# A change to a kernel

A Trainium2 kernel in Tile. Each change is traced through the code before it is run; then its result is given, and at the end why.

## The inputs

From the reference program:

~~~python
D_MODEL = 1024
BATCH = 1
SEQ = 512
DEPTH = 1
MIX_WIDTH = D_MODEL
GDN_HEAD_DIM = 128
GDN_WIDTH = MIX_WIDTH // 2
GDN_HEADS = GDN_WIDTH // GDN_HEAD_DIM
GDN_CONV = 4
GDN_CHUNK = 64
MOBA_HEAD_DIM = 128
MOBA_WIDTH = MIX_WIDTH - GDN_WIDTH
MOBA_HEADS = MOBA_WIDTH // MOBA_HEAD_DIM
MOBA_BLOCK = 256
MOBA_TOPK = 3
MOBA_Q_CHUNK = 16
ROPE_THETA = 500000.0
ROPE_DIMS = MOBA_HEAD_DIM // 4
D_FF = 4 * D_MODEL
PLE_DIM = 256
RMS_EPS = 1e-6
IN_PROJ = 4 * GDN_WIDTH + 2 * GDN_HEADS + 3 * MOBA_WIDTH
IN_SPLITS = (GDN_WIDTH, 2 * GDN_WIDTH, 3 * GDN_WIDTH, 4 * GDN_WIDTH,
             4 * GDN_WIDTH + GDN_HEADS, 4 * GDN_WIDTH + 2 * GDN_HEADS,
             4 * GDN_WIDTH + 2 * GDN_HEADS + MOBA_WIDTH,
             4 * GDN_WIDTH + 2 * GDN_HEADS + 2 * MOBA_WIDTH)
kernel_name = "hybrid_gdn_moba_parallel_block"
_drawn_inputs = setup_inputs
def setup_inputs(seed: int = 0) -> dict:
    key = jax.random.key(seed)
    ks = jax.random.split(key, 18)
    f32 = jnp.float32
    def nrm(k, shape, scale):
        return jax.random.normal(k, shape, f32) * scale
    dt = jnp.exp(jax.random.uniform(ks[5], (DEPTH, GDN_HEADS), f32, math.log(1e-3), math.log(1e-1)))
    return {
        "x": nrm(ks[0], (BATCH, SEQ, D_MODEL), 1.0),
        "p": nrm(ks[1], (DEPTH, BATCH, SEQ, PLE_DIM), 1.0),
        "w_in": nrm(ks[2], (DEPTH, D_MODEL, IN_PROJ), D_MODEL ** -0.5),
        "conv_w": nrm(ks[3], (DEPTH, GDN_CONV, 3 * GDN_WIDTH), GDN_CONV ** -0.5),
        "a_log": jnp.log(jax.random.uniform(ks[4], (DEPTH, GDN_HEADS), f32, 1.0, 16.0)),
        "dt_bias": dt + jnp.log(-jnp.expm1(-dt)),
        "gdn_norm_w": 1.0 + nrm(ks[6], (DEPTH, GDN_HEAD_DIM), 0.02),
        "w_out": nrm(ks[7], (DEPTH, MIX_WIDTH, D_MODEL), MIX_WIDTH ** -0.5),
        "attn_pre_norm": 1.0 + nrm(ks[8], (DEPTH, D_MODEL), 0.02),
        "attn_post_norm": 1.0 + nrm(ks[9], (DEPTH, D_MODEL), 0.02),
        "mlp_pre_norm": 1.0 + nrm(ks[10], (DEPTH, D_MODEL), 0.02),
        "mlp_post_norm": 1.0 + nrm(ks[11], (DEPTH, D_MODEL), 0.02),
        "w_up": nrm(ks[12], (DEPTH, D_MODEL, D_FF), D_MODEL ** -0.5),
        "w_down": nrm(ks[13], (DEPTH, D_FF, D_MODEL), D_FF ** -0.5),
        "w_ple": nrm(ks[14], (DEPTH, PLE_DIM, D_MODEL), PLE_DIM ** -0.5),
        "w_ple_gate": nrm(ks[15], (DEPTH, D_MODEL, D_MODEL), D_MODEL ** -0.5),
    }
def setup_inputs(seed=0):
    import zlib
    import numpy as np
    out = dict(_drawn_inputs(seed))
    spreads = {}
    factors = {'gdn_norm_w': 10.845,
     'attn_post_norm': 10.621,
     'mlp_pre_norm': 14.76,
     'mlp_post_norm': 18.533}
    for name, (base, spread) in spreads.items():
        noise = np.random.default_rng([zlib.crc32(name.encode()), seed]).standard_normal(out[name].shape)
        drawn = base * np.exp(spread * noise) if base else spread * noise
        out[name] = __import__('jax').numpy.asarray(drawn.astype(out[name].dtype))
    for name, factor in factors.items():
        out[name] = (out[name] * factor).astype(out[name].dtype)
    return out
~~~

## The kernel

This version passes the check below.

~~~python
from contextlib import ExitStack
import numpy as np
import concourse.bass as bass
import concourse.tile as tile
from concourse import mybir
from concourse._compat import with_exitstack
F32 = mybir.dt.float32
F32R = mybir.dt.float32r
AF = mybir.ActivationFunctionType
ALU = mybir.AluOpType
AX = mybir.AxisListType.X
P = 128
T = 512
NT = T // P
D = 1024
KT = D // P
H = 4
DH = 128
FF = 4096
PLE = 256
EPS = 1e-6
ATT_SCALE = DH ** -0.5
C_Z = 1536
C_BA = 2048
C_MV = 2056
C_MQ = 2568
C_MK = 3080
BLK = 32
LVL = (32, 64)
K_ID = 0
K_TRI = 128
K_ONE = 256
K_LVL = 384
K_NEG = K_LVL + len(LVL) * 128
K_NGT = K_NEG + 128
K_END = K_NGT + 128
def constants():
    r = np.arange(P)
    c = np.zeros((P, K_END), np.float32)
    c[:, K_ID:K_ID + P] = np.eye(P)
    c[:, K_TRI:K_TRI + P] = r[:, None] <= r[None, :]
    c[:, K_ONE:K_ONE + P] = 1.0
    low = lambda s: (r[:, None] // (2 * s) == r[None, :] // (2 * s)) & (r[:, None] // s % 2 == 1) & (r[None, :] // s % 2 == 0)
    for i, s in enumerate(LVL):
        c[:, K_LVL + i * P:K_LVL + (i + 1) * P] = low(s)
    c[:, K_NEG:K_NEG + P] = np.where(r[None, :] > r[:, None], -3.0e38, 0.0)
    c[:, K_NGT:K_NGT + P] = np.where(r[None, :] < r[:, None], -3.0e38, 0.0)
    return c
def rope():
    inv = np.float32(500000.0) ** (-np.arange(16, dtype=np.float32) * np.float32(2.0 / 32))
    ang = np.arange(T, dtype=np.float32)[None, :] * inv[:, None].astype(np.float32)
    cos, sin = np.cos(ang), np.sin(ang)
    return np.concatenate([np.tile(np.concatenate([cos, cos]), (H, 1)), np.tile(np.concatenate([-sin, sin]), (H, 1))], 1)
@with_exitstack
def hybrid_layer(ctx: ExitStack, tc: tile.TileContext, x, p, w_in, w_out, w_up, w_down, w_ple, w_gate,
                 norms, small, consts, rot, out):
    nc = tc.nc
    PS = bass.MemoryType.PSUM
    cp = ctx.enter_context(tc.tile_pool(name="cp", bufs=1))
    wp = ctx.enter_context(tc.tile_pool(name="wp", bufs=1))
    act = ctx.enter_context(tc.tile_pool(name="act", bufs=1))
    ph2 = ExitStack()
    ps = ctx.enter_context(tc.tile_pool(name="ps", bufs=1, space=PS))
    def pmm(name):
        return ps.tile([P, 512], F32, tag="mm", bufs=2, name=name)
    def ptr(name):
        return ps.tile([P, 512], F32, tag="tr", bufs=2, name=name)
    def plv(name):
        return ps.tile([P, 512], F32, tag="lv", bufs=2, name=name)
    def pmo(name):
        return ps.tile([P, 512], F32, tag="mo", bufs=2, name=name)
    turn_no = [0]
    def pany(name):
        turn_no[0] += 1
        return (pmm, plv, pmo)[turn_no[0] % 3](name)
    def j4(ap):
        return ap.rearrange("p (j c) -> p j c", j=4)
    def bc(ap):
        return ap[:, None, :].to_broadcast([P, 4, ap.shape[-1]])
    def col(ap):
        return ap[:, :, None].to_broadcast([P, ap.shape[1], P])
    ph1 = ExitStack()
    e = ph1.enter_context(tc.tile_pool(name="e", bufs=1))
    kc = cp.tile([P, K_END], F32, name="kc")
    sm = cp.tile([P, 57], F32, name="sm")
    nw0 = e.tile([P, D], F32, name="nw0")
    x_h = [e.tile([P, D], F32, tag="x", bufs=4, name=f"x{t}") for t in range(NT)]
    load_x = lambda t: nc.sync.dma_start(x_h[t], x[t * P:(t + 1) * P, :])
    p_in = e.tile([P, NT, PLE], F32, name="p_in")
    nc.sync.dma_start(kc[:, K_ID:K_ID + P], consts[:, K_ID:K_ID + P])
    nc.sync.dma_start(p_in, p.rearrange("(t q) c -> q t c", q=P))
    warm = cp.tile([P, 1], F32, name="warm")
    nc.vector.memset(warm, 0.0)
    nc.scalar.activation(warm, warm, AF.Square)
    ident = kc[:, K_ID:K_ID + P]
    tri = kc[:, K_TRI:K_TRI + P]
    ones = kc[:, K_ONE:K_ONE + P]
    lvl = [kc[:, K_LVL + i * P:K_LVL + (i + 1) * P] for i in range(len(LVL))]
    neg = kc[:, K_NEG:K_NEG + P]
    ngt = kc[:, K_NGT:K_NGT + P]
    conv_w = sm[:, 0:48].rearrange("p (f i) -> p f i", i=4)
    gnorm = sm[:, 48:49]
    alog = sm[:, 49:53]
    dtb = sm[:, 53:57]
    half = cp.tile([P, 16], F32, name="half")
    nc.gpsimd.memset(half, -0.5)
    root = cp.tile([P, 4], F32, name="root")
    nc.gpsimd.memset(root, 0.5)
    def rsqrt(dst, ss, scale, n, eps=EPS):
        nc.gpsimd.tensor_scalar(dst, ss, scale, eps, op0=ALU.mult, op1=ALU.add)
        nc.gpsimd.tensor_tensor(dst, dst, half[:, :n], op=ALU.pow)
    more, loads = None, []
    def load_w(src, k0, nk, cols, name):
        n = nk * cols
        raw = wp.tile([P, 1040], F32, tag="raw", bufs=3, name=f"{name}_r")
        own = more and len(loads) % 8 > 3
        loads.append(name)
        hi = (more if own else wp).tile([P, 1040], F32R, tag="hi", bufs=4, name=f"{name}_h")
        lo = (more if own else wp).tile([P, 1040], F32R, tag="lo", bufs=4, name=f"{name}_l")
        nc.sync.dma_start(raw[:, :n].rearrange("p (k c) -> p k c", k=nk),
                          src[k0 * P:(k0 + nk) * P, :].rearrange("(k p) c -> p k c", p=P))
        nc.scalar.copy(hi[:, :n], raw[:, :n])
        nc.vector.tensor_sub(lo[:, :n], raw[:, :n], hi[:, :n].bitcast(F32))
        return (hi[:, :n].rearrange("p (k c) -> p k c", k=nk), lo[:, :n].rearrange("p (k c) -> p k c", k=nk))
    def load_chunk(src, cols, name, nk=KT):
        per = min(nk, 1024 // cols if cols <= 512 else 2)
        got = []
        for k0 in range(0, nk, per):
            hi, lo = load_w(src, k0, per, cols, f"{name}_{k0}")
            got += [(hi[:, i, :], lo[:, i, :]) for i in range(per)]
        return got
    def load_rows(src, name, order):
        got = {}
        for k0 in order:
            hi, lo = load_w(src, k0, 2, 512, f"{name}_{k0}")
            for i in range(2):
                got[k0 + i] = (hi[:, i, :], lo[:, i, :])
        return got
    def mm3(dst, l, r, start, stop, w_right=False):
        nc.tensor.matmul(dst, l[0], r[0], start=start, stop=False)
        ops = [(l[0], r[1]), (l[1], r[0])]
        for i, (a, b) in enumerate(ops[::-1] if w_right else ops):
            nc.tensor.matmul(dst, a, b, start=False, stop=stop and i == 1)
    def split_act(name, tag):
        return (act.tile([P, 512], F32R, tag=tag, bufs=16, name=f"{name}h"),
                act.tile([P, 512], F32R, tag=tag, bufs=16, name=f"{name}l"))
    def split_big(name):
        return (act.tile([P, KT, T], F32R, tag="Ah", bufs=1, name=f"{name}h"),
                act.tile([P, KT, T], F32R, tag="Al", bufs=1, name=f"{name}l"))
    def put_split(dst, src):
        nc.scalar.copy(dst[0], src)
        nc.vector.tensor_sub(dst[1], src, dst[0].bitcast(F32))
    def transpose_in(u, dst, t, name):
        for q in range(2):
            pt = ptr(f"{name}{t}_{q}")
            for i in range(4):
                k = 4 * q + i
                nc.tensor.transpose(pt[:, i * P:(i + 1) * P], u[:, k * P:(k + 1) * P], ident)
            s = (slice(None), slice(4 * q, 4 * q + 4), slice(t * P, (t + 1) * P))
            put_split((dst[0][s], dst[1][s]), j4(pt))
    uT = split_big("uT")
    dr = ctx.enter_context(tc.tile_pool(name="dr", bufs=1, space=bass.MemoryType.DRAM))
    hf = lambda i: slice(i * 512, (i + 1) * 512)
    wl = [load_chunk(w_ple[:, hf(i)], 512, f"wl{i}", nk=2) for i in range(2)]
    load_x(0)
    nc.sync.dma_start(nw0, norms[0:1, :].to_broadcast([P, D]))
    wv = []
    for t in range(NT):
        wv += load_chunk(w_in[t * 256:(t + 1) * 256, C_BA:C_BA + 520], 520, f"wv{t}", nk=2)
        if t == 0:
            load_x(1)
        if t == 1:
            load_x(2)
            load_x(3)
    nc.sync.dma_start(sm, small)
    nc.sync.dma_start(kc[:, P:], consts[:, P:])
    tk = lambda t: slice(t * P, (t + 1) * P)
    ple = dr.tile([2, T, 512], F32, name="ple")
    pT = [e.tile([P, 2, T], F32R, name=n) for n in ("pTh", "pTl")]
    for t in range(NT):
        pt = ptr(f"ppt{t}")
        for k in range(2):
            nc.tensor.transpose(pt[:, tk(k)], p_in[:, t, tk(k)], ident)
        put_split((pT[0][:, :, tk(t)], pT[1][:, :, tk(t)]), pt[:, 0:2 * P].rearrange("p (k c) -> p k c", k=2))
    def embed(i):
        for t in range(NT):
            pt = pany(f"pl{i}_{t}")
            for k in range(2):
                mm3(pt, (pT[0][:, k, tk(t)], pT[1][:, k, tk(t)]), wl[i][k], k == 0, k == 1, True)
            s = e.tile([P, 512], F32, tag="pl", bufs=8, name=f"pls{i}_{t}")
            (nc.vector.tensor_copy if t % 2 else nc.scalar.copy)(s, pt)
            nc.sync.dma_start(ple[i, tk(t), :], s)
    for t in range(NT):
        ss = e.tile([P, 1], F32, tag="s1", bufs=4, name=f"ss{t}")
        u = e.tile([P, D], F32, tag="u", bufs=2, name=f"u{t}")
        nc.scalar.activation(u, x_h[t], AF.Square, accum_out=ss)
        r = e.tile([P, 1], F32, tag="r1", bufs=4, name=f"r{t}")
        rsqrt(r, ss, 1.0 / D, 1)
        nc.vector.scalar_tensor_tensor(u, x_h[t], r, nw0, op0=ALU.mult, op1=ALU.mult)
        transpose_in(u, uT, t, "ut")
    for i in range(2):
        embed(i)
    ph1.close()
    g = ph2.enter_context(tc.tile_pool(name="g", bufs=1, reuse_waits="tile"))
    ba = g.tile([P, NT, 8], F32, name="ba")
    mov = g.tile([P, NT, 512], F32, name="mov")
    for t in range(NT):
        pts = []
        for a in (0, 260):
            pt = pany(f"wv{t}_{a}")
            for k in range(KT):
                mm3(pt[:, :260], (uT[0][:, k, tk(t)], uT[1][:, k, tk(t)]), (wv[k][0][:, a:a + 260], wv[k][1][:, a:a + 260]),
                    k == 0, k == KT - 1, True)
            pts.append(pt)
        nc.vector.tensor_copy(ba[:, t, :], pts[0][:, 0:8])
        nc.scalar.copy(mov[:, t, 0:252], pts[0][:, 8:260])
        nc.scalar.copy(mov[:, t, 252:512], pts[1][:, 0:260])
    n16 = lambda name: g.tile([P, H, NT], F32, name=name)
    beta, gg, e1, e2, zz, pp = (n16(n) for n in ("beta", "gg", "e1", "e2", "zz", "pp"))
    ba_t = ba.rearrange("p t c -> p c t")
    nc.scalar.activation(e1, ba_t[:, 0:4, :], AF.Exp, scale=-1.0)
    nc.vector.tensor_scalar_add(e1, e1, 1.0)
    nc.vector.reciprocal(beta, e1)
    dtb4 = dtb[:, :, None].to_broadcast([P, H, NT])
    nc.vector.tensor_add(gg, ba_t[:, 4:8, :], dtb4)
    nc.vector.scalar_tensor_tensor(e1, gg, -1.0, gg, op0=ALU.mult, op1=ALU.max)
    nc.scalar.activation(e1, e1, AF.Exp, scale=-1.0)
    nc.vector.tensor_scalar_add(e2, e1, 2.0)
    nc.vector.reciprocal(e2, e2)
    nc.vector.tensor_mul(e1, e1, e2)
    nc.vector.tensor_mul(zz, e1, e1)
    nc.vector.tensor_scalar(pp, zz, 1.0 / 17, None, op0=ALU.mult)
    for c in (15, 13, 11, 9, 7, 5, 3, 1):
        nc.vector.scalar_tensor_tensor(pp, pp, 1.0 / c, zz if c > 1 else e1, op0=ALU.add, op1=ALU.mult)
    nc.vector.tensor_scalar(gg, gg, 0.0, 0.5, op0=ALU.max, op1=ALU.mult)
    nc.vector.tensor_add(pp, pp, gg)
    ea = g.tile([P, H], F32, name="ea")
    nc.scalar.activation(ea, alog, AF.Exp)
    nc.vector.tensor_scalar_mul(ea, ea, -2.0)
    gpad = g.tile([P, P], F32, name="gpad")
    nc.gpsimd.memset(gpad, 0.0)
    nc.vector.tensor_mul(gpad[:, 0:16].rearrange("p (h t) -> p h t", h=H), pp, ea[:, :, None].to_broadcast([P, H, NT]))
    def proj_conv(c, h, y):
        f = c * 4 + h
        w = load_chunk(w_in[:, f * P:(f + 1) * P], P, f"w{c}{h}")
        pm = pmm(f"pc{c}{h}")
        for k in range(KT):
            mm3(pm, w[k], (uT[0][:, k, :], uT[1][:, k, :]), k == 0, k == KT - 1)
        nc.scalar.activation(y, pm, AF.Copy, scale=conv_w[:, f, 3:4])
        for i in (1, 2, 3):
            nc.vector.scalar_tensor_tensor(y[:, i:], pm[:, :T - i], conv_w[:, f, 3 - i:4 - i], y[:, i:],
                                           op0=ALU.mult, op1=ALU.add)
        th = g.tile([P, T], F32, tag="F", bufs=3, name=f"th{c}{h}")
        nc.scalar.activation(th, y, AF.Tanh, scale=0.5)
        nc.vector.scalar_tensor_tensor(y, th, 1.0, y, op0=ALU.add, op1=ALU.mult)
    def turned(src, name):
        pt = ptr(name)
        for j in range(4):
            nc.tensor.transpose(pt[:, tk(j)], src[:, tk(j)], ident)
        return pt
    def sumsq(src, dst, name):
        for j in range(4):
            jk = g.tile([P, P], F32, tag="junk", bufs=2, name=f"{name}{j}")
            nc.scalar.activation(jk, src[:, tk(j)], AF.Square, accum_out=dst[:, j:j + 1])
    small4 = lambda name: g.tile([P, 4], F32, name=name)
    XX = [g.tile([P, 16, P], F32, tag="X", bufs=2, name=n) for n in ("XT", "X")]
    for x_ in XX:
        nc.gpsimd.memset(x_, 0.0)
    scr = dr.tile([16, 4, BLK, BLK], F32, name="scr")
    scx = dr.tile([2, 16, 4, BLK, BLK], F32, name="scx")
    gc, gl, eg, dk, neg_eg = (g.tile([P, 16], F32, name=n) for n in ("gc", "gl", "eg", "dk", "neg_eg"))
    hs = lambda h: slice(4 * h, 4 * h + 4)
    E = []
    def decays():
        pg = plv("pgc")
        nc.tensor.matmul(pg[:, 0:P], tri, gpad, start=True, stop=True)
        nc.tensor.matmul(pg[:, P:2 * P], ones, gpad, start=True, stop=True)
        nc.vector.tensor_copy(gc, pg[:, 0:16])
        nc.vector.tensor_copy(gl, pg[:, P:P + 16])
        nc.vector.tensor_sub(dk, gl, gc)
        nc.scalar.activation(dk, dk, AF.Exp)
        nc.scalar.activation(eg, gc, AF.Exp)
        nc.scalar.activation(gl, gl, AF.Exp)
        nc.vector.tensor_scalar_mul(neg_eg, eg, -1.0)
        for h in range(H):
            pG = plv(f"pG{h}")
            for j in range(4):
                nc.tensor.transpose(pG[:, tk(j)], gc[:, 4 * h + j:4 * h + j + 1].to_broadcast([P, P]), ident)
            Eh = act.tile([P, 4, P], F32, tag="B", bufs=16, name=f"E{h}")
            for j in range(4):
                nc.vector.scalar_tensor_tensor(Eh[:, j, :], pG[:, tk(j)], gc[:, 4 * h + j:4 * h + j + 1], ngt,
                                               op0=ALU.subtract, op1=ALU.add)
            nc.scalar.activation(Eh, Eh, AF.Exp)
            E.append(Eh)
    kF, kd, NTt, rho, irt = [], [], [], [], []
    def key_head(h):
        kf = kF[h]
        pkk = plv(f"pkk{h}")
        for j in range(4):
            nc.tensor.matmul(pkk[:, tk(j)], kf[:, tk(j)], kf[:, tk(j)], start=True, stop=True)
        pk = turned(kf, f"ptk{h}")
        ss, rh, ir = (small4(f"{n}{h}") for n in ("ssk", "rho", "irt"))
        sumsq(pk, ss, f"jk{h}")
        nc.vector.tensor_scalar_add(ss, ss, 4 * EPS)
        nc.vector.reciprocal(rh, ss)
        nc.vector.tensor_mul(rh, rh, beta[:, h, :])
        nc.gpsimd.tensor_tensor(ir, ss, root, op=ALU.pow)
        nc.gpsimd.tensor_scalar(ir, ir, 0.5, None, op0=ALU.mult)
        rho.append(rh)
        irt.append(ir)
        nt = act.tile([P, 4, P], F32, tag="B", bufs=16, name=f"NT{h}")
        for j in range(4):
            nc.vector.scalar_tensor_tensor(nt[:, j, :], pkk[:, tk(j)], rh[:, j:j + 1], E[h][:, j, :],
                                           op0=ALU.mult, op1=ALU.mult)
        NTt.append(nt)
        for b in range(4):
            s = slice(b * BLK, (b + 1) * BLK)
            nc.sync.dma_start(scr[hs(h), b].rearrange("j r c -> r j c"), nt[s, :, s])
        kdh = g.tile([P, 4, P], F32, tag="kd", bufs=4, name=f"kd{h}")
        nc.vector.tensor_mul(kdh, j4(pk), col(dk[:, hs(h)]))
        kd.append(kdh)
    for h in range(H):
        kF.append(g.tile([P, T], F32, tag="kF", bufs=4, name=f"kF{h}"))
        proj_conv(1, h, kF[h])
        if h == 1:
            decays()
            key_head(0)
        if h:
            key_head(h)
    M = g.tile([64, 2, BLK, BLK], F32, tag="M", bufs=1, name="M")
    N_, V_ = M[:, 0], M[:, 1]
    flat = lambda ap: ap.rearrange("p r c -> p (r c)")
    nc.gpsimd.memset(flat(V_), 0.0)
    nc.gpsimd.memset(flat(V_)[:, ::BLK + 1], 1.0)
    nc.sync.dma_start(flat(N_), scr.rearrange("u b r c -> (u b) (r c)"))
    for k in range(BLK - 1):
        a, b = k + 1, BLK - 1 - k
        tm = g.tile([64, a, b], F32, tag="tm", bufs=2, name=f"tm{k}")
        nc.vector.tensor_mul(tm, V_[:, :a, k:k + 1].to_broadcast([64, a, b]), N_[:, k:k + 1, a:].to_broadcast([64, a, b]))
        nc.vector.tensor_sub(V_[:, :a, a:], V_[:, :a, a:], tm)
    nc.sync.dma_start(scx[0].rearrange("u b r c -> (u b) (r c)"), flat(V_))
    nc.scalar.copy(N_.rearrange("p r c -> p c r"), V_)
    nc.sync.dma_start(scx[1].rearrange("u b r c -> (u b) (r c)"), flat(N_))
    for i in (1, 0):
        for b in range(4):
            s = slice(b * BLK, (b + 1) * BLK)
            nc.sync.dma_start(XX[i][s, :, s], scx[i, :, b].rearrange("u r c -> r u c"))
    u0, mixT = [], {}
    def gdn_head(h):
        qf = g.tile([P, T], F32, tag="qF", bufs=2, name=f"qF{h}")
        proj_conv(0, h, qf)
        pkq = ptr(f"pkq{h}")
        for j in range(4):
            nc.tensor.matmul(pkq[:, tk(j)], kF[h][:, tk(j)], qf[:, tk(j)], start=True, stop=True)
        at = g.tile([P, 4, P], F32, tag="AT", bufs=2, name=f"AT{h}")
        nc.vector.tensor_mul(at, j4(pkq), E[h])
        pq = turned(qf, f"ptq{h}")
        ss, rq = small4(f"ssq{h}"), small4(f"rq{h}")
        sumsq(pq, ss, f"jq{h}")
        rsqrt(rq, ss, 1.0, 4, 4 * EPS)
        nc.gpsimd.tensor_scalar(rq, rq, ATT_SCALE, None, op0=ALU.mult)
        vf = g.tile([P, T], F32, tag="F", bufs=3, name=f"vF{h}")
        proj_conv(2, h, vf)
        pv = turned(vf, f"pv{h}")
        u = g.tile([P, 4, P], F32, tag="u0", bufs=4, name=f"u{h}")
        nc.vector.tensor_mul(u, j4(pv), col(irt[h]))
        u0.append(u)
        def scan():
            S = None
            for j in range(4):
                n = f"{j}{h}"
                rhs = o = u[:, j, :]
                c1 = slice(4 * h + j, 4 * h + j + 1)
                if j:
                    p1 = plv(f"ks{n}")
                    nc.tensor.matmul(p1[:, 0:P], kF[h][:, tk(j)], S, start=True, stop=True)
                    nc.tensor.matmul(p1[:, P:2 * P], qf[:, tk(j)], S, start=True, stop=True)
                    nc.vector.scalar_tensor_tensor(rhs, p1[:, 0:P], neg_eg[:, c1], rhs, op0=ALU.mult, op1=ALU.add)
                p2 = plv(f"vn{n}")
                nc.tensor.matmul(p2[:, 0:P], XT[:, 4 * h + j, :], rhs, start=True, stop=True)
                vn = g.tile([P, P], F32, tag="vn", bufs=4, name=f"vn{n}_s")
                nc.scalar.activation(vn, p2[:, 0:P], AF.Copy, scale=rho[h][:, j:j + 1])
                if j:
                    nc.scalar.activation(o, p1[:, P:2 * P], AF.Copy, scale=eg[:, c1])
                p3 = plv(f"po{n}")
                if j < 3:
                    nc.tensor.matmul(p3[:, P:2 * P], kd[h][:, j, :], vn, start=True, stop=True)
                nc.tensor.matmul(p3[:, 0:P], at[:, j, :], vn, start=True, stop=True)
                if j < 3:
                    S2 = g.tile([P, P], F32, tag="S", bufs=4, name=f"S{n}")
                    if j:
                        nc.vector.scalar_tensor_tensor(S2, S, gl[:, c1], p3[:, P:2 * P], op0=ALU.mult, op1=ALU.add)
                    else:
                        nc.vector.tensor_copy(S2, p3[:, P:2 * P])
                    S = S2
                if j:
                    nc.vector.tensor_add(o, p3[:, 0:P], o)
                else:
                    nc.scalar.copy(o, p3[:, 0:P])
        def finish():
            s = small4(f"so{h}")
            sumsq(u.rearrange("p j c -> p (j c)"), s, f"jo{h}")
            nc.vector.tensor_mul(s, s, rq)
            nc.vector.tensor_mul(s, s, rq)
            rsqrt(s, s, 1.0 / DH, 4)
            nc.vector.scalar_tensor_tensor(s, s, 0.5, rq, op0=ALU.mult, op1=ALU.mult)
            for j in range(4):
                nc.scalar.activation(u[:, j, :], u[:, j, :], AF.Copy, scale=s[:, j:j + 1])
        return scan, finish
    rope_t = g.tile([P, 2, T], F32, name="rope")
    nc.sync.dma_start(rope_t, rot.rearrange("q (i t) -> q i t", i=2))
    def proj_rot(c0, name):
        dst = [act.tile([P, T], F32, tag="B", bufs=16, name=f"{name}{h}") for h in range(H)]
        a, b = (g.tile([P, T], F32, tag=n, bufs=1, name=f"{name}{n}") for n in ("ra", "rb"))
        for h in range(H):
            r = slice(32 * h, 32 * h + 32)
            w = load_chunk(w_in[:, c0 + h * P:c0 + (h + 1) * P], P, f"w{name}{h}")
            pm = pmm(f"p{name}{h}")
            for k in range(KT):
                mm3(pm, w[k], (uT[0][:, k, :], uT[1][:, k, :]), k == 0, k == KT - 1)
            nc.scalar.copy(dst[h], pm)
            nc.scalar.copy(a[r], pm[r])
            for i in range(2):
                nc.sync.dma_start(b[32 * h + 16 * i:32 * h + 16 * i + 16], a[32 * h + 16 - 16 * i:32 * h + 32 - 16 * i])
        nc.vector.tensor_mul(a, a, rope_t[:, 0])
        nc.vector.tensor_mul(b, b, rope_t[:, 1])
        nc.vector.tensor_add(b, a, b)
        for h in range(H):
            r = slice(32 * h, 32 * h + 32)
            nc.sync.dma_start(dst[h][r], b[r])
        return dst
    mok, moq = proj_rot(C_MK, "mk"), proj_rot(C_MQ, "mq")
    heads = [gdn_head(0)]
    XT, X = XX
    left = lambda ap, n: ap.rearrange("p (a c) -> p a c", c=2 * n)[:, :, 0:n]
    h64 = lambda pt: pt[:, 0:256].rearrange("p (j c) -> p j c", c=64)
    for i, n in enumerate(LVL):
        for h in range(H):
            py = plv(f"py{i}{h}")
            for j in range(4):
                nc.tensor.matmul(h64(py)[:, j, :], NTt[h][:, j, :], left(X[:, 4 * h + j, :], n), start=True, stop=True)
            Y = g.tile([P, 4, 64], F32, tag="Y", bufs=2, name=f"Y{i}{h}")
            mask = left(lvl[i], n)[:, None, :, :].to_broadcast([P, 4, 64 // n, n])
            cut = lambda ap: ap.rearrange("p j (a c) -> p j a c", c=n)
            nc.vector.tensor_mul(cut(Y), cut(h64(py)), mask)
            pw = plv(f"pw{i}{h}")
            if n < 64:
                for j in range(4):
                    nc.tensor.matmul(h64(pw)[:, j, :], XT[:, 4 * h + j, :], Y[:, j, :], start=True, stop=True)
                xl = X[:, hs(h), :].rearrange("p j (a c) -> p j a c", c=2 * n)[:, :, :, 0:n]
                nc.vector.tensor_sub(xl, xl, cut(h64(pw)))
                px = plv(f"px{i}{h}")
                for j in range(4):
                    nc.tensor.transpose(px[:, tk(j)], X[:, 4 * h + j, :], ident)
                nc.scalar.copy(XT[:, hs(h), :], j4(px))
            else:
                pw_ = h64(pw)[0:64]
                for j in range(4):
                    nc.tensor.matmul(pw_[:, j, :], Y[:, j, :], XT[:, 4 * h + j, 64:], start=True, stop=True)
                nc.vector.tensor_sub(XT[0:64, hs(h), 64:], XT[0:64, hs(h), 64:], pw_)
    def moba_head(h):
        PT = g.tile([P, 4, T], F32, tag="M", bufs=1, name=f"PT{h}")
        for i in range(4):
            N = (i + 1) * P
            sc = pmo(f"sc{h}_{i}")
            nc.tensor.matmul(sc[:, :N], moq[h][:, tk(i)], mok[h][:, :N], start=True, stop=True)
            nc.vector.tensor_add(sc[:, tk(i)], sc[:, tk(i)], neg)
            mx = g.tile([P, 1], F32, tag="mx", bufs=3, name=f"mx{h}_{i}")
            nc.vector.reduce_max(mx, sc[:, :N], axis=AX)
            nc.vector.tensor_scalar_mul(mx, mx, -ATT_SCALE)
            pr = g.tile([P, T], F32, tag="pr", bufs=2, name=f"pr{h}_{i}")
            sum_ = g.tile([P, 1], F32, tag="sum", bufs=3, name=f"sum{h}_{i}")
            nc.scalar.activation(pr[:, :N], sc[:, :N], AF.Exp, bias=mx, scale=ATT_SCALE, accum_out=sum_)
            nc.vector.reciprocal(sum_, sum_)
            nc.vector.tensor_scalar(pr[:, :N], pr[:, :N], sum_, None, op0=ALU.mult)
            pt = pmo(f"prt{h}_{i}")
            for j in range(i + 1):
                nc.tensor.transpose(pt[:, tk(j)], pr[:, tk(j)], ident)
            nc.scalar.copy(PT[:, 0:i + 1, tk(i)], pt[:, :N].rearrange("p (j c) -> p j c", c=P))
        po = pmo(f"pav{h}")
        for j in range(4):
            nc.tensor.matmul(po[:, j * P:], mov[:, j, tk(h)], PT[:, j, j * P:], start=j == 0, stop=j == 3)
        mixT[4 + h] = split_act(f"mx{h}", "B")
        put_split(mixT[4 + h], po)
    ends = []
    for h in range(H):
        scan, finish = heads[0] if h == 0 else gdn_head(h)
        scan()
        ends.append(finish)
        moba_head(h)
        if h:
            ends.pop(0)()
    ends.pop(0)()
    for h in range(H):
        w = load_chunk(w_in[:, C_Z + h * P:C_Z + (h + 1) * P], P, f"wz{h}")
        pz = pmm(f"pz{h}")
        for k in range(KT):
            mm3(pz, w[k], (uT[0][:, k, :], uT[1][:, k, :]), k == 0, k == KT - 1)
        z = g.tile([P, T], F32, tag="qF", bufs=2, name=f"z{h}")
        nc.scalar.activation(z, pz, AF.Tanh, scale=0.5)
        nc.vector.scalar_tensor_tensor(z, z, 1.0, pz, op0=ALU.add, op1=ALU.mult)
        pt = turned(u0[h].rearrange("p j c -> p (j c)"), f"pot{h}")
        nc.vector.scalar_tensor_tensor(z, pt, gnorm, z, op0=ALU.mult, op1=ALU.mult)
        m = split_act(f"mg{h}", "B")
        nc.scalar.copy(m[0], z)
        nc.vector.tensor_sub(m[1], z, m[0].bitcast(F32))
        mixT[h] = m
    ph2.close()
    m_ = ctx.enter_context(tc.tile_pool(name="m", bufs=1, reuse_waits="tile"))
    more = ctx.enter_context(tc.tile_pool(name="wp2", bufs=1, reuse_waits="tile"))
    loads.clear()
    nw = []
    for i in (1, 2):
        w_t = m_.tile([P, D], F32, tag="nw", bufs=2, name=f"nw{i}")
        nc.sync.dma_start(w_t, norms[i:i + 1, :].to_broadcast([P, D]))
        nw.append(w_t)
    h_t = [m_.tile([P, D], F32, name=f"h{t}") for t in range(NT)]
    def sum_half(src, dst, name):
        jk = m_.tile([P, 512], F32, tag="njk", bufs=2, name=f"{name}j")
        nc.scalar.activation(jk, src, AF.Square, accum_out=dst)
    def ss_tile(name):
        return m_.tile([P, 2], F32, tag="ns", bufs=10, name=f"{name}s")
    def norm_r(ss, name):
        r = m_.tile([P, 1], F32, tag="nr", bufs=3, name=f"{name}r")
        nc.gpsimd.tensor_add(r, ss[:, 0:1], ss[:, 1:2])
        rsqrt(r, r, 1.0 / D, 1)
        return r
    u2T = split_big("u2T")
    wo = load_rows(w_out[:, hf(0)], "wo0", (4, 6, 0, 2))
    ks = (4, 5, 6, 7, 0, 1, 2, 3)
    def out_proj(pt, t, k):
        mm3(pt, (mixT[k][0][:, tk(t)], mixT[k][1][:, tk(t)]), wo[k], k == ks[0], k == ks[-1])
    po_ss = [ss_tile(f"pn{t}") for t in range(NT)]
    pts = [pany(f"po0{t}") for t in range(NT)]
    for k in ks:
        for t in range(NT):
            out_proj(pts[t], t, k)
    for t in range(NT):
        pt = pts[t]
        nc.vector.tensor_copy(h_t[t][:, hf(0)], pt)
        sum_half(pt, po_ss[t][:, 0:1], f"pn0{t}")
    wo = load_rows(w_out[:, hf(1)], "wo1", (4, 6, 0, 2))
    xrs, r2s = [], []
    EARLY = 4
    w_b = {}
    def load_up(b):
        w_b[b] = load_chunk(w_up[:, tk(b)], P, f"wu{b}")
    for b in range(EARLY):
        load_up(b)
    for t in range(NT):
        xr = m_.tile([P, D], F32, tag="acc", bufs=4, name=f"xr{t}")
        nc.sync.dma_start(xr, x[tk(t), :])
        pt = pany(f"po1{t}")
        for k in ks:
            out_proj(pt, t, k)
            if t > 1 and k == ks[1]:
                transpose_in(xrs[t - 2], u2T, t - 2, "u2")
        sum_half(pt, po_ss[t][:, 1:2], f"pn1{t}")
        r = norm_r(po_ss[t], f"pn{t}")
        ss = ss_tile(f"mn{t}")
        for i, src in enumerate((h_t[t][:, hf(0)], pt)):
            hh = h_t[t][:, hf(i)]
            nc.vector.scalar_tensor_tensor(hh, src, r, nw[0][:, hf(i)], op0=ALU.mult, op1=ALU.mult)
            nc.vector.tensor_add(hh, hh, xr[:, hf(i)])
        for i in range(2):
            hh = h_t[t][:, hf(i)]
            nc.vector.tensor_mul(xr[:, hf(i)], hh, nw[1][:, hf(i)])
            sum_half(hh, ss[:, i:i + 1], f"mn{i}{t}")
        xrs.append(xr)
        r2 = m_.tile([P, 1], F32, tag="r2", bufs=4, name=f"r2_{t}")
        nc.gpsimd.tensor_add(r2, ss[:, 0:1], ss[:, 1:2])
        nc.gpsimd.tensor_scalar(r2, r2, 1.0 / D, EPS, op0=ALU.mult, op1=ALU.add)
        nc.vector.reciprocal(r2, r2)
        r2s.append(r2)
    NG = 4
    f_b = {}
    def up(b, c0, c1):
        if b not in w_b:
            load_up(b)
        if b not in f_b:
            f_b[b] = split_act(f"f{b}", "B")
        w, ft = w_b[b], f_b[b]
        pt = pany(f"pu{b}_{c0}")
        n = c1 - c0
        for k in range(KT):
            mm3(pt[:, :n], w[k], (u2T[0][:, k, c0:c1], u2T[1][:, k, c0:c1]), k == 0, k == KT - 1)
        a = m_.tile([P, 512], F32, tag="ra", bufs=3, name=f"a{b}_{c0}")
        nc.scalar.activation(a[:, :n], pt[:, :n], AF.Relu)
        nc.scalar.activation(ft[0][:, c0:c1], a[:, :n], AF.Square)
        nc.vector.tensor_mul(a[:, :n], a[:, :n], a[:, :n])
        nc.vector.tensor_sub(ft[1][:, c0:c1], a[:, :n], ft[0][:, c0:c1].bitcast(F32))
    for b in range(EARLY):
        up(b, 0, T // 2)
        if b in (0, 2):
            transpose_in(xrs[2 + b // 2], u2T, 2 + b // 2, "u2")
    for b in range(EARLY):
        up(b, T // 2, T)
    acc = [m_.tile([P, D], F32, tag="acc", bufs=4, name=f"acc{t}") for t in range(NT)]
    def finish(t):
        r = norm_r(po_ss[t], f"qn{t}")
        for i in range(2):
            a, hh = acc[t][:, hf(i)], h_t[t][:, hf(i)]
            nc.vector.scalar_tensor_tensor(a, a, r, nw[2][:, hf(i)], op0=ALU.mult, op1=ALU.mult)
            nc.vector.tensor_add(hh, hh, a)
    for gi in range(NG):
        for b in range(8 * gi, 8 * gi + 8):
            if b >= EARLY:
                up(b, 0, T)
        f = [f_b[8 * gi + k] for k in range(8)]
        if gi == NG - 1:
            h2T = split_big("h2T")
            nw.append(m_.tile([P, D], F32, tag="nw", bufs=2, name="nw3"))
            nc.sync.dma_start(nw[2], norms[3:4, :].to_broadcast([P, D]))
        for i in range(2):
            w = load_chunk(w_down[gi * D:(gi + 1) * D, hf(i)], 512, f"wd{gi}_{i}")
            pts = [pany(f"pd{gi}_{i}_{t}") for t in range(NT)]
            def down(t, k):
                mm3(pts[t], (f[k][0][:, tk(t)], f[k][1][:, tk(t)]), w[k], k == 0, k == 7)
            def evac(t):
                if gi == 0:
                    nc.scalar.mul(acc[t][:, hf(i)], pts[t], r2s[t])
                else:
                    a = acc[t][:, hf(i)]
                    nc.vector.scalar_tensor_tensor(a, pts[t], r2s[t], a, op0=ALU.mult, op1=ALU.add)
            if gi < NG - 1:
                for k in range(8):
                    for t in range(NT):
                        down(t, k)
                for t in range(NT):
                    evac(t)
                continue
            for t in range(NT):
                for k in range(8):
                    down(t, k)
                evac(t)
                if i == 0:
                    po_ss[t] = ss_tile(f"qn{t}")
                sum_half(acc[t][:, hf(i)], po_ss[t][:, i:i + 1], f"qn{i}{t}")
                if i == 1:
                    finish(t)
                    if t:
                        transpose_in(h_t[t - 1], h2T, t - 1, "h2")
    for i in range(2):
        wg = load_chunk(w_gate[:, hf(i)], 512, f"wg{i}")
        for t in range(NT):
            for c0, c1 in ((0, 512),) if (i, t) != (1, NT - 1) else ((0, 256), (256, 512)):
                n = c1 - c0
                cs = slice(i * 512 + c0, i * 512 + c1)
                pl = m_.tile([P, 512], F32, tag="pl", bufs=3, name=f"ple{i}_{t}_{c0}")
                nc.sync.dma_start(pl[:, :n], ple[i, tk(t), c0:c1])
                pt = pany(f"pg{i}_{t}_{c0}")
                for k in range(KT):
                    mm3(pt[:, :n], (h2T[0][:, k, tk(t)], h2T[1][:, k, tk(t)]), (wg[k][0][:, c0:c1], wg[k][1][:, c0:c1]),
                        k == 0, k == KT - 1)
                s = m_.tile([P, 512], F32, tag="ra", bufs=3, name=f"sg{i}_{t}_{c0}")
                nc.scalar.activation(s[:, :n], pt[:, :n], AF.Tanh, scale=0.5)
                nc.vector.scalar_tensor_tensor(s[:, :n], s[:, :n], 1.0, pl[:, :n], op0=ALU.add, op1=ALU.mult)
                nc.vector.scalar_tensor_tensor(s[:, :n], s[:, :n], 0.5, h_t[t][:, cs], op0=ALU.mult, op1=ALU.add)
                nc.sync.dma_start(out[tk(t), cs], s[:, :n])
            if (i, t) == (0, 1):
                transpose_in(h_t[-1], h2T, NT - 1, "h2")
_INS = ["x", "p", "w_in", "w_out", "w_up", "w_down", "w_ple", "w_ple_gate"]
def kernel(**inputs):
    import concourse.bacc as bacc
    from concourse.bass_utils import run_bass_kernel_spmd
    nc = bacc.Bacc("TRN2", target_bir_lowering=False, num_devices=1)
    a = {k: np.asarray(v) for k, v in inputs.items()}
    arrays = {}
    for name in _INS:
        v = a[name]
        arrays[name] = np.ascontiguousarray(v.reshape(v.shape[-2:]))
    col = np.arange(128).reshape(4, 32)
    swap = lambda h: [h if i == 0 else 0 if i == h else i for i in range(4)]
    head = np.concatenate([128 * h + col[swap(h)].ravel() for h in range(H)])
    order = np.concatenate([np.arange(C_MV), 3080 + np.arange(512), 2056 + head, 2568 + head])
    arrays["w_in"] = np.ascontiguousarray(arrays["w_in"][:, order])
    arrays["norms"] = np.concatenate([a[k] for k in ("attn_pre_norm", "attn_post_norm", "mlp_pre_norm", "mlp_post_norm")], 0)
    conv = a["conv_w"][0].reshape(4, 12, P).transpose(2, 1, 0).reshape(P, 48)
    wide = lambda v: np.broadcast_to(v.reshape(1, -1), (P, v.size))
    arrays["small"] = np.ascontiguousarray(np.concatenate(
        [conv, a["gdn_norm_w"].reshape(P, 1), wide(a["a_log"]), wide(a["dt_bias"])], 1))
    arrays["consts"] = constants()
    arrays["rope"] = rope()
    args = [nc.dram_tensor(f"in_{n}", v.shape, mybir.dt.from_np(v.dtype), kind="ExternalInput").ap() for n, v in arrays.items()]
    args.append(nc.dram_tensor("out", (T, D), F32, kind="ExternalOutput").ap())
    with tile.TileContext(nc) as tc:
        hybrid_layer(tc, *args)
    r = run_bass_kernel_spmd(nc, [{f"in_{n}": v for n, v in arrays.items()}], core_ids=[0])
    return r.results[0]["out"].reshape(1, T, D)
~~~

## The check

Each version is built for the chip and then run in the instruction-level simulator with its race detector on. The run must end, and the outputs must be finite and agree with the reference within bounds. A version can fail by a data race, a semaphore race, a deadlock, NaN or inf, wrong values, a read of memory that it has not written, or a refusal by the build. The simulator fills memory that was never written with NaN and refuses most reads of bytes that still belong to an earlier tile. Tile gives a tile its slot at its first write; tiles of one tag take their slots in the order in which the code first writes them, while other ready work may be reordered; a deadlock over slots is found when the kernel is built.

## Change 1, to the kernel above

~~~diff
--- before.py
+++ after.py
@@ -345,73 +345,11 @@
         for b in range(4):
             s = slice(b * BLK, (b + 1) * BLK)
             nc.sync.dma_start(XX[i][s, :, s], scx[i, :, b].rearrange("u r c -> r u c"))
-    u0, mixT = [], {}
-    def gdn_head(h):
-        qf = g.tile([P, T], F32, tag="qF", bufs=2, name=f"qF{h}")
-        proj_conv(0, h, qf)
-        pkq = ptr(f"pkq{h}")
-        for j in range(4):
-            nc.tensor.matmul(pkq[:, tk(j)], kF[h][:, tk(j)], qf[:, tk(j)], start=True, stop=True)
-        at = g.tile([P, 4, P], F32, tag="AT", bufs=2, name=f"AT{h}")
-        nc.vector.tensor_mul(at, j4(pkq), E[h])
-        pq = turned(qf, f"ptq{h}")
-        ss, rq = small4(f"ssq{h}"), small4(f"rq{h}")
-        sumsq(pq, ss, f"jq{h}")
-        rsqrt(rq, ss, 1.0, 4, 4 * EPS)
-        nc.gpsimd.tensor_scalar(rq, rq, ATT_SCALE, None, op0=ALU.mult)
-        vf = g.tile([P, T], F32, tag="F", bufs=3, name=f"vF{h}")
-        proj_conv(2, h, vf)
-        pv = turned(vf, f"pv{h}")
-        u = g.tile([P, 4, P], F32, tag="u0", bufs=4, name=f"u{h}")
-        nc.vector.tensor_mul(u, j4(pv), col(irt[h]))
-        u0.append(u)
-        def scan():
-            S = None
-            for j in range(4):
-                n = f"{j}{h}"
-                rhs = o = u[:, j, :]
-                c1 = slice(4 * h + j, 4 * h + j + 1)
-                if j:
-                    p1 = plv(f"ks{n}")
-                    nc.tensor.matmul(p1[:, 0:P], kF[h][:, tk(j)], S, start=True, stop=True)
-                    nc.tensor.matmul(p1[:, P:2 * P], qf[:, tk(j)], S, start=True, stop=True)
-                    nc.vector.scalar_tensor_tensor(rhs, p1[:, 0:P], neg_eg[:, c1], rhs, op0=ALU.mult, op1=ALU.add)
-                p2 = plv(f"vn{n}")
-                nc.tensor.matmul(p2[:, 0:P], XT[:, 4 * h + j, :], rhs, start=True, stop=True)
-                vn = g.tile([P, P], F32, tag="vn", bufs=4, name=f"vn{n}_s")
-                nc.scalar.activation(vn, p2[:, 0:P], AF.Copy, scale=rho[h][:, j:j + 1])
-                if j:
-                    nc.scalar.activation(o, p1[:, P:2 * P], AF.Copy, scale=eg[:, c1])
-                p3 = plv(f"po{n}")
-                if j < 3:
-                    nc.tensor.matmul(p3[:, P:2 * P], kd[h][:, j, :], vn, start=True, stop=True)
-                nc.tensor.matmul(p3[:, 0:P], at[:, j, :], vn, start=True, stop=True)
-                if j < 3:
-                    S2 = g.tile([P, P], F32, tag="S", bufs=4, name=f"S{n}")
-                    if j:
-                        nc.vector.scalar_tensor_tensor(S2, S, gl[:, c1], p3[:, P:2 * P], op0=ALU.mult, op1=ALU.add)
-                    else:
-                        nc.vector.tensor_copy(S2, p3[:, P:2 * P])
-                    S = S2
-                if j:
-                    nc.vector.tensor_add(o, p3[:, 0:P], o)
-                else:
-                    nc.scalar.copy(o, p3[:, 0:P])
-        def finish():
-            s = small4(f"so{h}")
-            sumsq(u.rearrange("p j c -> p (j c)"), s, f"jo{h}")
-            nc.vector.tensor_mul(s, s, rq)
-            nc.vector.tensor_mul(s, s, rq)
-            rsqrt(s, s, 1.0 / DH, 4)
-            nc.vector.scalar_tensor_tensor(s, s, 0.5, rq, op0=ALU.mult, op1=ALU.mult)
-            for j in range(4):
-                nc.scalar.activation(u[:, j, :], u[:, j, :], AF.Copy, scale=s[:, j:j + 1])
-        return scan, finish
     rope_t = g.tile([P, 2, T], F32, name="rope")
     nc.sync.dma_start(rope_t, rot.rearrange("q (i t) -> q i t", i=2))
     def proj_rot(c0, name):
         dst = [act.tile([P, T], F32, tag="B", bufs=16, name=f"{name}{h}") for h in range(H)]
-        a, b = (g.tile([P, T], F32, tag=n, bufs=1, name=f"{name}{n}") for n in ("ra", "rb"))
+        a, b = (g.tile([P, T], F32, tag="AT", bufs=3, name=f"{name}{n}") for n in ("ra", "rb"))
         for h in range(H):
             r = slice(32 * h, 32 * h + 32)
             w = load_chunk(w_in[:, c0 + h * P:c0 + (h + 1) * P], P, f"w{name}{h}")
@@ -430,7 +368,6 @@
             nc.sync.dma_start(dst[h][r], b[r])
         return dst
     mok, moq = proj_rot(C_MK, "mk"), proj_rot(C_MQ, "mq")
-    heads = [gdn_head(0)]
     XT, X = XX
     left = lambda ap, n: ap.rearrange("p (a c) -> p a c", c=2 * n)[:, :, 0:n]
     h64 = lambda pt: pt[:, 0:256].rearrange("p (j c) -> p j c", c=64)
@@ -458,6 +395,73 @@
                 for j in range(4):
                     nc.tensor.matmul(pw_[:, j, :], Y[:, j, :], XT[:, 4 * h + j, 64:], start=True, stop=True)
                 nc.vector.tensor_sub(XT[0:64, hs(h), 64:], XT[0:64, hs(h), 64:], pw_)
+    u0, qF, AT, rqs, mixT = [], [], [], [], {}
+    def gdn_head(h):
+        qf = g.tile([P, T], F32, tag="qF", bufs=3, name=f"qF{h}")
+        proj_conv(0, h, qf)
+        pkq = ptr(f"pkq{h}")
+        for j in range(4):
+            nc.tensor.matmul(pkq[:, tk(j)], kF[h][:, tk(j)], qf[:, tk(j)], start=True, stop=True)
+        at = g.tile([P, 4, P], F32, tag="AT", bufs=3, name=f"AT{h}")
+        nc.vector.tensor_mul(at, j4(pkq), E[h])
+        pq = turned(qf, f"ptq{h}")
+        ss, rq = small4(f"ssq{h}"), small4(f"rq{h}")
+        sumsq(pq, ss, f"jq{h}")
+        rsqrt(rq, ss, 1.0, 4, 4 * EPS)
+        nc.gpsimd.tensor_scalar(rq, rq, ATT_SCALE, None, op0=ALU.mult)
+        vf = g.tile([P, T], F32, tag="F", bufs=3, name=f"vF{h}")
+        proj_conv(2, h, vf)
+        pv = turned(vf, f"pv{h}")
+        u = g.tile([P, 4, P], F32, tag="u0", bufs=4, name=f"u{h}")
+        nc.vector.tensor_mul(u, j4(pv), col(irt[h]))
+        u0.append(u)
+        qF.append(qf)
+        AT.append(at)
+        rqs.append(rq)
+    def scan(heads):
+        S = {}
+        for j in range(4):
+            p1, p2, p3, vn = {}, {}, {}, {}
+            at4 = lambda h: slice(4 * h + j, 4 * h + j + 1)
+            o = {h: u0[h][:, j, :] for h in heads}
+            if j:
+                for h in heads:
+                    p1[h] = plv(f"ks{j}{h}")
+                    nc.tensor.matmul(p1[h][:, 0:P], kF[h][:, tk(j)], S[h], start=True, stop=True)
+                    nc.tensor.matmul(p1[h][:, P:2 * P], qF[h][:, tk(j)], S[h], start=True, stop=True)
+                    nc.vector.scalar_tensor_tensor(o[h], p1[h][:, 0:P], neg_eg[:, at4(h)], o[h], op0=ALU.mult, op1=ALU.add)
+            for h in heads:
+                p2[h] = plv(f"vn{j}{h}")
+                nc.tensor.matmul(p2[h][:, 0:P], XT[:, 4 * h + j, :], o[h], start=True, stop=True)
+                vn[h] = g.tile([P, P], F32, tag="vn", bufs=4, name=f"vn{j}{h}_s")
+                nc.scalar.activation(vn[h], p2[h][:, 0:P], AF.Copy, scale=rho[h][:, j:j + 1])
+                if j:
+                    nc.scalar.activation(o[h], p1[h][:, P:2 * P], AF.Copy, scale=eg[:, at4(h)])
+            for h in heads:
+                p3[h] = plv(f"po{j}{h}")
+                if j < 3:
+                    nc.tensor.matmul(p3[h][:, P:2 * P], kd[h][:, j, :], vn[h], start=True, stop=True)
+                nc.tensor.matmul(p3[h][:, 0:P], AT[h][:, j, :], vn[h], start=True, stop=True)
+                if j < 3:
+                    S2 = g.tile([P, P], F32, tag="S", bufs=4, name=f"S{j}{h}")
+                    if j:
+                        nc.vector.scalar_tensor_tensor(S2, S[h], gl[:, at4(h)], p3[h][:, P:2 * P], op0=ALU.mult, op1=ALU.add)
+                    else:
+                        nc.vector.tensor_copy(S2, p3[h][:, P:2 * P])
+                    S[h] = S2
+                if j:
+                    nc.vector.tensor_add(o[h], p3[h][:, 0:P], o[h])
+                else:
+                    nc.scalar.copy(o[h], p3[h][:, 0:P])
+    def finish(h):
+        s, u, rq = small4(f"so{h}"), u0[h], rqs[h]
+        sumsq(u.rearrange("p j c -> p (j c)"), s, f"jo{h}")
+        nc.vector.tensor_mul(s, s, rq)
+        nc.vector.tensor_mul(s, s, rq)
+        rsqrt(s, s, 1.0 / DH, 4)
+        nc.vector.scalar_tensor_tensor(s, s, 0.5, rq, op0=ALU.mult, op1=ALU.mult)
+        for j in range(4):
+            nc.scalar.activation(u[:, j, :], u[:, j, :], AF.Copy, scale=s[:, j:j + 1])
     def moba_head(h):
         PT = g.tile([P, 4, T], F32, tag="M", bufs=1, name=f"PT{h}")
         for i in range(4):
@@ -482,21 +486,20 @@
             nc.tensor.matmul(po[:, j * P:], mov[:, j, tk(h)], PT[:, j, j * P:], start=j == 0, stop=j == 3)
         mixT[4 + h] = split_act(f"mx{h}", "B")
         put_split(mixT[4 + h], po)
-    ends = []
-    for h in range(H):
-        scan, finish = heads[0] if h == 0 else gdn_head(h)
-        scan()
-        ends.append(finish)
+    for h in (0, 2):
+        gdn_head(h)
+        gdn_head(h + 1)
+        scan((h, h + 1))
         moba_head(h)
-        if h:
-            ends.pop(0)()
-    ends.pop(0)()
+        moba_head(h + 1)
+        finish(h)
+        finish(h + 1)
     for h in range(H):
         w = load_chunk(w_in[:, C_Z + h * P:C_Z + (h + 1) * P], P, f"wz{h}")
         pz = pmm(f"pz{h}")
         for k in range(KT):
             mm3(pz, w[k], (uT[0][:, k, :], uT[1][:, k, :]), k == 0, k == KT - 1)
-        z = g.tile([P, T], F32, tag="qF", bufs=2, name=f"z{h}")
+        z = g.tile([P, T], F32, tag="qF", bufs=3, name=f"z{h}")
         nc.scalar.activation(z, pz, AF.Tanh, scale=0.5)
         nc.vector.scalar_tensor_tensor(z, z, 1.0, pz, op0=ALU.add, op1=ALU.mult)
         pt = turned(u0[h].rearrange("p j c -> p (j c)"), f"pot{h}")
~~~

### Trace

1. The hunks, in order.
   - Hunk 1 removes `gdn_head` with its inner `scan` and `finish` from before `proj_rot`. It moves the rotary scratch `a, b` from tags `ra`/`rb` (one slot each) to tag `AT`, `bufs=3`.
   - Hunk 2 removes `heads = [gdn_head(0)]`, so head 0 is no longer projected before the `LVL` loop.
   - Hunk 3 adds, after the `LVL` loop, a `gdn_head(h)` with `qF` and `AT` at `bufs=3` and lists `qF`, `AT`, `rqs`. It adds `scan(heads)`, which interleaves two heads per chunk `j` through `plv`, and `finish(h)`.
   - Hunk 4 drives the heads in pairs (0,1) and (2,3): two `gdn_head`, one `scan`, two `moba_head`, two `finish`. `z` takes `qF` at `bufs=3`.

2. Space. Each of `ra` and `rb` held 512 × 4 = 2048 bytes per partition, so 4096 bytes go. `qF` grows from 2 to 3 slots (+2048) and `AT` from 2 to 3 (+2048). The net is 0 bytes. `[P, T]` and `[P, 4, P]` are both 2048 bytes, so sharing the tag does not enlarge it. PSUM keeps four tags of 2 slots with 2 KiB tiles, which is 8 banks, the number the Trainium skill gives per partition.

3. Do the `AT` slots turn over? First writes come in this order: mk `a`, mk `b`, mq `a`, mq `b`, AT0, AT1, AT2, AT3. The mk `a` is last read by `nc.vector.tensor_add(b, a, b)`, and mk `b` by the DMAs into `dst[h][r]`. All of that precedes the mq `b` write and depends on nothing later. AT0 and AT1 can take slots left by the rotary tiles once the mq DMAs finish. AT2 and AT3 come in the second pair, after `scan((0, 1))` has listed the reads of AT0 and AT1. The tag itself makes no cycle.

4. Do the `qF` slots turn over? qF0, qF1 and qF2 fill three slots. qF3 needs the release of qF0, whose last read is the `p1[h][:, P:2 * P]` matmul in the first `scan`, written earlier in the code. The four `z` tiles follow the second scan. This closes provided the first scan ends, which is examined below.

5. Producers of the moved reads. `kF`, `E`, `irt`, `rho`, `kd` are filled by the key phase before both the old and the new place. `XT, X = XX` is bound before the new `scan`. `u0[h]`, `qF[h]`, `AT[h]`, `rqs[h]` are appended in head order 0 to 3, so index h matches the head. `at4` is a lambda used within the same `j` trip, so its late binding of `j` does no harm. `finish(h)` reads `rqs[h]`, written by GpSimd in `gdn_head`.

6. Tag `B`, 16 slots: E 4, NT 4, mk 4, mq 4 fill it. mx0 and mx1 now need four slots before `gdn_head(2)` reads `E[2]`. The NT tiles end with the `LVL` loop and E0, E1 with the first pair's `at`, so at least six slots are free by then from the pool. No need for the slot of E2 follows from these lines.

7. Now `scan` and tag `lv`: `plv` is `tag="lv", bufs=2`, unchanged by the diff. For `heads = (0, 1)`, `j = 0`, there is no `p1`. `p2[0]` takes slot A and `p2[1]` slot B. Each is read only by its `vn[h]` activation and then released. `p3[0]` takes one slot after `vn[0]`, and `p3[1]` the other. Each is released after `tensor_copy(S2, ...)` and `nc.scalar.copy(o[h], p3[h][:, 0:P])`. The first chunk completes.

8. `j = 1`. The first inner loop writes both `p1[0]` and `p1[1]` before any `p2`. Each takes a slot as the `p3` tiles of `j = 0` go, so both `lv` slots now hold `p1` tiles. The columns `0:P` are read at once by the vector operation that updates `o[h]`. The columns `P:2P`, however, are read only in the next inner loop by `nc.scalar.activation(o[h], p1[h][:, P:2 * P], AF.Copy, scale=eg[:, at4(h)])`.

9. Can `p2[0]` obtain a slot at this point? Its first write is `nc.tensor.matmul(p2[h][:, 0:P], XT[:, 4 * h + j, :], o[h], ...)`. It needs `p1[0]` or `p1[1]` released.
   - `p1[0]` is released only after the activation that copies it into `o[0]`. That activation overwrites `o[0]`, which the `p2[0]` matmul reads as its moving operand. It is later in the code, so the write-after-read dependence makes it wait for that very matmul.
   - `p1[1]` is released only after the activation that overwrites `o[1]`, which waits for the `p2[1]` matmul. `p2[1]` is first written after `p2[0]` in the same tag, and itself needs a slot.
   
   The cycle is: `p2[0]` matmul → slot of a `p1` → activation into `o` → `p2` matmul.

10. Could reordering of ready work open it? The activation on `p1[0]` cannot go ahead of the matmul, because moving it would change the `o[0]` that the matmul must read; the tracked dependence is on data. Could `p1[1]` be postponed so that `p2[0]` gets its slot first? Within tag `lv` the first writes follow the code's order, and `ks11` precedes `vn10`. Could another tag serve? All three names call `plv`, and no fallback is printed.

11. The removed scan tells why two slots were enough before. With a single head, `p1` held one slot and `p2` the other. The activation into `o` then freed `p1`, and `vn` freed `p2`, before `p3` was asked for. At most two `lv` tiles were alive. The paired form needs a third live tile at the `p2[0]` write.

12. Remaining places, briefly. `vn` and `S`, four slots each, hold two tiles per chunk, and the `S` of chunk `j` is read together with the new `S2`, which makes four. `F` with three slots holds at most two live tiles in `gdn_head`. No GpSimd instruction gains a PSUM operand: the `rsqrt` operands are all SBUF tiles.

13. Forecast. The producers, the `AT`, `qF` and `B` tags and the space close. The `lv` tag at `j = 1` of the first pair does not: two slots are held by `p1[0]` and `p1[1]`, whose releases depend on `p2` matmuls that themselves need one of those slots. This holds on every schedule and is met when slots are assigned, at the build, before any value could be computed. A deadlock over PSUM slots is expected.

Verdict before the run: it deadlocks (chance of passing: 2 in 100).

### Result

The version deadlocked.

~~~text
DeadlockException: Deadlock detected!
Tile vn10_1733 (needed by I-1734, InstMatmult from kernel.py::435) is waiting for a slot of tag 'lv' of pool 'ps' (bufs=2); all of that tag's slots are held by ks10_1725, ks11_1729.
Tile qF3_2099 (needed by I-2131, InstActivation from kernel.py::249) is waiting for a slot of tag 'qF' of pool 'g' (bufs=3); all of that tag's slots are held by qF0_1485, qF1_1595, qF2_1989.
Tile wo0_4_h_2687 (needed by I-2690, InstTensorCopy from kernel.py::122) is waiting for a slot of tag 'hi' of pool 'wp' (bufs=4); all of that tag's slots are held by wz0_0_h_2494, wz1_0_h_2538, wz2_0_h_2582, wz3_0_h_2626.
Tile pz0_2499 (needed by I-2500, InstMatmult from kernel.py::140) is waiting for a slot of tag 'mm' of pool 'ps' (bufs=2); all of that tag's slots are held by pc03_2106, pc23_2170.
Tile wo0_2_r_2704 (needed by I-2707, InstDMACopy from kernel.py::120) is waiting for a slot of tag 'raw' of pool 'wp' (bufs=3); all of that tag's slots are held by wo0_0_r_2698, wo0_4_r_2686, wo0_6_r_2692.
If the tiles on a line above must be live at the same time, raise bufs= for their tag or give some of them another tag.
  line 689, in kernel: with tile.TileContext(nc) as tc:
~~~

## Trying a fix

Steps 8 and 9 found this fault: at `j = 1` of the first pair, `ks10` and `ks11` fill both slots of tag `lv`, and `vn10` waits for a third. The lines on `qF3`, `pz0`, `wo0_4_h` and `wo0_2_r` likely stand behind that stall.

~~~diff
--- before.py
+++ after.py
@@ -427,5 +427,5 @@
             if j:
                 for h in heads:
-                    p1[h] = plv(f"ks{j}{h}")
+                    p1[h] = ptr(f"ks{j}{h}")
                     nc.tensor.matmul(p1[h][:, 0:P], kF[h][:, tk(j)], S[h], start=True, stop=True)
                     nc.tensor.matmul(p1[h][:, P:2 * P], qF[h][:, tk(j)], S[h], start=True, stop=True)
~~~

The two `p1` tiles take both `tr` slots, whose earlier tiles, through `pv1`, end with operations written before the scan. Tag `lv` then holds only `p2` and `p3`, two at once, and each `vn` frees a slot for a `p3`. The activations into `o` free `p1` before the next chunk. PSUM stays at 8 banks. The next pair's `pkq` waits for the scan without a cycle. A hidden second fault is the remaining risk. Chance of passing: 93 in 100.

The patched version passed the check.

The run confirms that the patched version builds and gives right values in the check; on a chip it was not run. It does not test the `tr` choice against others. The patch cures the fault and keeps the pairing. It gives up an overlap: `pkq2` must wait for a `p1` of the first scan's last chunk. Tag `mo`, through `pmo`, is another place for `p1`, at the cost of making `moba_head` wait there.

## Why change 1 failed

The rule that decides is slot reuse only after a tile's last read, together with the code's write-after-read order on `o[h]`; both come from the kernel's lines and Tile's slot order. Before the change, one head's `p1` and `p2` were the only two `lv` tiles alive at that point, and both were released before `p3` asked for a slot, so two slots were enough.

On a chip. The build stops while the instructions are being ordered, so no program exists and nothing reaches a chip.

The trace in hindsight. The forecast was right, and steps 8 to 10 decided it; they hold.

The recount agrees: `qF` and `AT` gain 2048 bytes each, `ra` and `rb` give back 4096, and tag `B` is full at 16 once mq is written. Step 4 made the turnover of `qF` conditional on the first scan ending. The patched version leaves the slot counts of `AT`, `qF`, `F`, `S`, `mm`, `raw` and `hi` as they are and passes, so the message's further lines were consequences of the stall and no second fault was hidden.

To carry over. When a scan over one head is rewritten to interleave two, count the tiles of each tag alive at every first write. A tile whose last read must follow an instruction that needs a slot of the same tag counts as held until then.
